# A change to a kernel

A Trainium2 kernel in raw Bass. Each change is traced through the code before it is run; then its result is given, and at the end why.

## The inputs

From the reference program:

~~~python
D_MODEL = 1024
BATCH = 1
SEQ = 256
DEPTH = 1
RET_HEADS = 4
RET_QK_DIM = 64
RET_V_DIM = 128
RET_CHUNK = 128
RET_WIDTH = RET_HEADS * RET_V_DIM
MOBA_HEADS = 8
MOBA_HEAD_DIM = 64
MOBA_WIDTH = MOBA_HEADS * MOBA_HEAD_DIM
MOBA_BLOCK = 256
MOBA_TOPK = 3
MOBA_QBLOCK = 64
REL_BUCKETS = 32
REL_MAX_DIST = 128
D_FF = -(-8 * D_MODEL // (3 * 256)) * 256
MIX_WIDTH = RET_WIDTH + MOBA_WIDTH
IN_COLS = 2 * RET_HEADS * RET_QK_DIM + 2 * RET_WIDTH + 3 * MOBA_WIDTH
EPS = 1e-6
ROPE_BASE = 10000.0
kernel_name = "hybrid_retention_moba_sandwich_block"
_drawn_inputs = setup_inputs
def setup_inputs(seed: int = 0) -> dict:
    key = jax.random.key(seed)
    ks = jax.random.split(key, 12)
    f32 = jnp.float32
    def w(k, shape, fan_in):
        return jax.random.normal(k, shape, f32) * fan_in ** -0.5
    def gain(k):
        return 1.0 + 0.02 * jax.random.normal(k, (DEPTH, D_MODEL), f32)
    return {
        "x": jax.random.normal(ks[0], (BATCH, SEQ, D_MODEL), f32),
        "w_in": w(ks[1], (DEPTH, D_MODEL, IN_COLS), D_MODEL),
        "w_out": w(ks[2], (DEPTH, MIX_WIDTH, D_MODEL), MIX_WIDTH),
        "pre_mix_norm": gain(ks[3]),
        "post_mix_norm": gain(ks[4]),
        "pre_ffn_norm": gain(ks[5]),
        "post_ffn_norm": gain(ks[6]),
        "rel_bias": 0.5 * jax.random.normal(ks[7], (REL_BUCKETS, MOBA_HEADS), f32),
        "w_gate": w(ks[8], (DEPTH, D_MODEL, D_FF), D_MODEL),
        "w_up": w(ks[9], (DEPTH, D_MODEL, D_FF), D_MODEL),
        "w_down": w(ks[10], (DEPTH, D_FF, D_MODEL), D_FF),
    }
def setup_inputs(seed=0):
    import zlib
    import numpy as np
    out = dict(_drawn_inputs(seed))
    spreads = {}
    factors = {'post_mix_norm': 3.484, 'pre_ffn_norm': 3.235, 'post_ffn_norm': 4.753}
    for name, (base, spread) in spreads.items():
        noise = np.random.default_rng([zlib.crc32(name.encode()), seed]).standard_normal(out[name].shape)
        drawn = base * np.exp(spread * noise) if base else spread * noise
        out[name] = __import__('jax').numpy.asarray(drawn.astype(out[name].dtype))
    for name, factor in factors.items():
        out[name] = (out[name] * factor).astype(out[name].dtype)
    return out
~~~

## The kernel

This version passes the check below. Parts that the changes do not touch are left out, as marked.

~~~python
import math
from contextlib import ExitStack
import numpy as np
import concourse.bass as bass
from concourse import mybir
F32 = mybir.dt.float32
F32R = mybir.dt.float32r
BF16 = mybir.dt.bfloat16
ALU = mybir.AluOpType
ACT = mybir.ActivationFunctionType
AX_X = mybir.AxisListType.X
P = 128
D = 1024
S = 256
NT = S // P
NK = D // P
RH, RD, RV = 4, 64, 128
MH, MD = 8, 64
MB = MH * MD // P
IN_COLS = 2 * RH * RD + 2 * RH * RV + 3 * MH * MD
DFF = -(-8 * D // (3 * 256)) * 256
EPS = 1e-6
BUCKETS, MAX_DIST = 32, 128
CW = 512
UNIT = 1024
RQK_COL, RV_COL, RG_COL, MQ_COL, MK_COL, MV_COL = range(6)
ORDER = [MQ_COL, MK_COL, MV_COL, RQK_COL, RV_COL, RG_COL]
NG = IN_COLS // CW
UPG = NK * CW // UNIT
KPU = UNIT // CW
N_IN = NG * UPG
WOUT_K = [4, 5, 6, 7, 0, 1, 2, 3]
N_OUT = len(WOUT_K)
FG = 256
NF = DFF // FG
GU = NK * 2 * FG // UNIT
DN = FG * D // (P * UNIT)
PER = GU + DN
RAW = 6
RING = 8
DRING = 4
HALVED = 4
WARM = 10
LEAD = 4
LO_UNITS = {16: [], 17: [20], 18: [21], 19: [22, 23]}
MASKED = 1e30
REV = 2 * P + S // 2
Q_T, K_T, S0, RQK_T = 6, 9, 10, 18
PT_LAG, PV_LAG = 2, 3
RS_SLOT = {19: [0], 20: [1, 2], 21: [3]}
RS_BANK = [0, 0, 1, 0]
RPV_SLOT = {21: [0, 1], 22: [2, 3]}
MIX_T = 22
def backwards(ap):
    *outer, (step, n) = [list(d) for d in ap.ap]
    return bass.AP(ap.tensor, ap.offset + (n - 1) * step, [*outer, [-step, n]])
def hybrid_layer(nc, xt, x, g_post_mix, g_pre_ffn, g_post_ffn, rel_bias,
                 w_in, w_out, w_gu, w_dn, ident_c, rope_c, decay_c, bucket_c, bias_row, out):
    with ExitStack() as ctx:
        def sb(name, shape, dt=F32, scope=ctx):
            return scope.enter_context(nc.sbuf_tensor(name, shape, dt))
        def sem(name):
            return ctx.enter_context(nc.semaphore(name))
        raw = sb("raw", [P, RAW, UNIT])
        w_hi = sb("w_hi", [P, RING, UNIT], F32R)
        w_lo = sb("w_lo", [P, RING, UNIT], F32R)
        a_hi = sb("a_hi", [P, NK, S], F32R)
        a_lo = sb("a_lo", [P, NK, S], F32R)
        m_hi = sb("m_hi", [P, NK, S], F32R)
        m_lo = sb("m_lo", [P, NK, S], F32R)
        xs = sb("xs", [P, NT, D])
        xg = sb("xg", [P, NT, D])
        gm = sb("gm", [P, D])
        gp = sb("gp", [P, D])
        junk = sb("junk", [P, CW])
        rot_b = junk
        ident = sb("ident", [P, P])
        ms = sb("ms", [P, 4, NT, 2])
        va = sb("va", [P, 4, NT])
        rstd = sb("rstd", [P, 4, NT])
        nq = sb("nq", [P, NT])
        half = sb("half", [P, RH])
        warm = sb("warm", [P, RH])
        X_, MIX_, X1_, F_ = range(4)
        RET_ = 4
        FACTORS = [(what, t) for what in (X_, RET_, MIX_, X1_, F_) for t in range(NT)]
        with ExitStack() as attn:
# ... lines 88 to 96 left out
            with ExitStack() as early:
                qn = sb("qn", [P, NT, CW], scope=early)
                kn = sb("kn", [P, NT, CW], scope=early)
                xT = sb("xT", [P, NK + NK * S], scope=early)
                rel = sb("rel", [BUCKETS + 1, MH], scope=early)
                bucket = sb("bucket", [BUCKETS + 1, REV], scope=early)
# ... lines 103 to 127 left out
        bank01 = ctx.enter_context(nc.psum_tensor("bank01", [P, 2, CW], F32))
        bank23 = ctx.enter_context(nc.psum_tensor("bank23", [P, 2, CW], F32))
        bank45 = ctx.enter_context(nc.psum_tensor("bank45", [P, 2, CW], F32))
        bank67 = ctx.enter_context(nc.psum_tensor("bank67", [P, 2, CW], F32))
        pj = [bank01, bank23]
        wk = bank45
        po = bank67
        ro = bank01
        pm = [bank67, bank23]
        ph = bank45
        def pg(g):
            return bank45 if isinstance(g, int) and g == 1 else bank01
        def pt(g):
            return bank01 if isinstance(g, int) and g == 0 else bank45
        pf = [bank67, bank23]
        raw_half = [sem(f"raw_half{i}") for i in range(HALVED)]
        raw_loaded = [sem(f"raw_loaded{i}") for i in range(RAW)]
        warmed = sem("warmed")
        hi_half = sem("hi_half")
        lo_half = sem("lo_half")
        hi_ready = sem("hi_ready")
        lo_ready = sem("lo_ready")
        w_used = sem("w_used")
        d_used = sem("d_used")
        xt_loaded = [sem(f"xt_loaded{i}") for i in range(NK // KPU)]
        xt_first = sem("xt_first")
        x_loaded = [sem(f"x_loaded{t}") for t in range(NT)]
        gm_loaded = sem("gm_loaded")
        gp_loaded = sem("gp_loaded")
        gf_loaded = sem("gf_loaded")
        ident_loaded = sem("ident_loaded")
        rope_loaded = sem("rope_loaded")
        decay_loaded = sem("decay_loaded")
        rel_loaded = sem("rel_loaded")
        rel_one = sem("rel_one")
        brow_done = sem("brow_done")
        brow_ready = sem("brow_ready")
        brow_stored = sem("brow_stored")
        bias_loaded = sem("bias_loaded")
        x_hi = sem("x_hi")
        x_lo = sem("x_lo")
        sq_done = sem("sq_done")
        stat = sem("stat")
        var_ready = sem("var_ready")
        half_ready = sem("half_ready")
        rstd_ready = sem("rstd_ready")
        nq_ready = sem("nq_ready")
        proj_done = sem("proj_done")
        q_nat = sem("q_nat")
        k_nat = sem("k_nat")
        v_nat = sem("v_nat")
        rv_nat = sem("rv_nat")
        rot_ready = sem("rot_ready")
        gate_ready = sem("gate_ready")
        q_turned = sem("q_turned")
        k_turned = sem("k_turned")
        r_turned = sem("r_turned")
        qT_ready = sem("qT_ready")
        kT_ready = sem("kT_ready")
        kT_odd = sem("kT_odd")
        kz_zeroed = sem("kz_zeroed")
        rqz_zeroed = sem("rqz_zeroed")
        rT_ready = sem("rT_ready")
        s_done = sem("s_done")
        l_ready = sem("l_ready")
        p_ready = sem("p_ready")
        pt_done = sem("pt_done")
        pT_ready = sem("pT_ready")
        pv_done = sem("pv_done")
        rs_done = sem("rs_done")
        rs_ready = sem("rs_ready")
        ro_done = sem("ro_done")
        sq4_done = sem("sq4_done")
        ret_ready = sem("ret_ready")
        mix_ready = sem("mix_ready")
        mix_turned = sem("mix_turned")
        mhi_ready = sem("mhi_ready")
        mlo_ready = sem("mlo_ready")
        wm_done = sem("wm_done")
        xg_ready = sem("xg_ready")
        hg_ready = sem("hg_ready")
# ... lines 209 to 225 left out
        def gu_n(g, s):
            return N_IN + N_OUT + GU + PER * (g - 1) + s
        def dn_n(g, j):
            if isinstance(g, int) and g == NF - 1:
                return N_IN + N_OUT + GU + PER * g + j
            return N_IN + N_OUT + GU + PER * g + GU + j
        assert PER == RAW
        def gain(k):
            return xT[:, k:k + 1]
        def x_block(k):
            return xT[:, NK + k * S:NK + (k + 1) * S]
        def wait_x_block(eng, k):
            if k == 0:
                eng.wait_ge(xt_first, 16)
            elif k == 1 or k % KPU == 0:
                eng.wait_ge(xt_loaded[k // KPU], 16)
        def wait_raw(eng, n, rounds=0):
            eng.wait_ge(raw_loaded[n % RAW], 16 * rounds + 16 * (n // RAW + 1))
        def wait_factor(eng, what, t):
            eng.wait_ge(rstd_ready, FACTORS.index((what, t)) + 1)
        def wait_projection(eng, group, t):
            if t == 0:
                eng.wait_ge(proj_done, group + 1)
            else:
                eng.wait_ge(w_used, UPG * (group + 1))
        def wait_mixer(eng, t, c):
            if (t, c) == (1, 1):
                eng.wait_ge(w_used, N_IN + N_OUT)
            else:
                eng.wait_ge(wm_done, 2 * t + c + 1)
        def wait_gate_up(eng, g, t):
            if t == 0:
                eng.wait_ge(gu_done, g + 1)
            else:
                eng.wait_ge(w_used, GU * g + (N_IN + N_OUT + GU))
        def wait_down(eng, g, t):
            if t == 0:
                eng.wait_ge(dn_done, g + 1)
            else:
                eng.wait_ge(d_used, DN * g + DN)
        block = ctx.enter_context(nc.Block())
        @block.sync
        def _(sp):
            def load(n, slot, src):
                if not (isinstance(n, int) and n < RAW):
                    sp.wait_ge(lo_ready, n - RAW + 1)
                sp.dma_start(raw[:, slot, :], src).then_inc(raw_loaded[slot], 16)
            def load_x(k0, k1, done):
                a, b = (NK + k0 * S if k0 else 0), NK + k1 * S
                sp.dma_start(xT[:, a:b], xt[:, a:b]).then_inc(done, 16)
            for n in range(N_IN):
                if 5 <= n < 5 + NT:
                    sp.dma_start(xs[:, n - 5, :], x[(n - 5) * P:(n - 4) * P, :]).then_inc(x_loaded[n - 5], 16)
                if n == 6:
                    sp.dma_start(ident[:, :], ident_c).then_inc(ident_loaded, 16)
                if n < HALVED:
                    for i in range(KPU):
                        sp.dma_start(raw[:, n, i * CW:(i + 1) * CW], w_in[n][:, i * CW:(i + 1) * CW]
                                     ).then_inc(raw_half[n] if i == 0 else raw_loaded[n], 16)
                        if n == 0:
                            load_x(i, i + 1, xt_first if i == 0 else xt_loaded[0])
                        elif i == 0:
                            load_x(KPU * n, KPU * (n + 1), xt_loaded[n])
                elif n < NK // KPU:
                    load_x(KPU * n, KPU * (n + 1), xt_loaded[n])
                    load(n, n % RAW, w_in[n])
                else:
                    load(n, n % RAW, w_in[n])
                if n == 12:
                    sp.dma_start(rope[:, :, :, :], rope_c).then_inc(rope_loaded, 16)
                if n == 15:
                    sp.dma_start(decay[:, :, :], decay_c).then_inc(decay_loaded, 16)
                if n == 16:
                    sp.dma_start(gp[:, :], g_pre_ffn.broadcast_to([P, D])).then_inc(gp_loaded, 16)
                if n == 18:
                    sp.dma_start(gm[:, :], g_post_mix.broadcast_to([P, D])).then_inc(gm_loaded, 16)
            for i in range(N_OUT):
                load(N_IN + i, (N_IN + i) % RAW, w_out[i])
            base = N_IN + N_OUT
            for s in range(GU):
                load(base + s, (base + s) % RAW, w_gu[s])
            def group(g, n0):
                for s in range(GU):
                    load(gu_n(g, s), (n0 + s) % RAW, w_gu[GU * g + s])
                for j in range(DN):
                    load(dn_n(g - 1, j), (n0 + GU + j) % RAW, w_dn[DN * (g - 1) + j])
            group(1, gu_n(1, 0))
            group(2, gu_n(2, 0))
            sp.wait_ge(gu_done, 1)
            sp.dma_start(gf[:, :], g_post_ffn.broadcast_to([P, D])).then_inc(gf_loaded, 16)
            with sp.Fori(3, NF - 1, 2) as g:
                group(g, gu_n(3, 0))
                group(g + 1, gu_n(4, 0))
            for j in range(DN):
                load(dn_n(NF - 1, j), dn_n(NF - 1, j) % RAW, w_dn[DN * (NF - 1) + j])
            for t in range(NT):
                for c in range(2):
                    sp.wait_ge(res_ready, 2 * t + c + 1)
                    sp.dma_start(out[t * P:(t + 1) * P, c * CW:(c + 1) * CW],
                                 res[:, t, c * CW:(c + 1) * CW]).then_inc(out_stored, 16)
            sp.wait_ge(out_stored, 16 * 2 * NT)
        @block.gpsimd
        def _(pool):
            def factor(i):
                what, t = FACTORS[i]
                src = rms4[:, t, :] if what == RET_ else va[:, what, t:t + 1]
                dst = rs4[:, t, :] if what == RET_ else rstd[:, what, t:t + 1]
                pool.wait_ge(var_ready, i + 1)
                pool.tensor_tensor(dst, src, half[:, 0:src.shape[1]], ALU.pow).then_inc(rstd_ready, 1)
# ... lines 335 to 342 left out
            pool.wait_ge(brow_ready, 1)
            pool.dma_start(bias_row, brow[:, :]).then_inc(brow_stored, 16)
            for i in range(NT):
                factor(i)
            pool.wait_ge(brow_stored, 16)
            pool.wait_ge(x_lo, NK)
            pool.dma_start(bias[:, :, :], bass.AP(bias_row.tensor, 0, [[1, P], [REV, MH], [1, S]])
                           ).then_inc(bias_loaded, 16)
            pool.wait_ge(k_turned, NT)
            pool.wait_ge(rstd_ready, NT)
            for odd in range(2):
                rows = slice(64 - 64 * odd, 128 - 64 * odd)
                pool.memset(rqz[rows, odd:RH:2, :], 0.0).then_inc(rqz_zeroed, 1)
                pool.wait_ge(rqz_zeroed, odd + 1)
            for what in (RET_, MIX_):
                for t in range(NT):
                    factor(FACTORS.index((what, t)))
            for c in range(2):
                cols = slice(c * CW, (c + 1) * CW)
                pool.wait_ge(mixn_ready, c + 1)
                pool.tensor_tensor(xs[:, 0, cols], xs[:, 0, cols], mix[:, 0, cols], ALU.add
                                   ).then_inc(x1_ready[0], 1)
            for t in range(NT):
                factor(FACTORS.index((X1_, t)))
            for t in range(NT):
                factor(FACTORS.index((F_, t)))
        @block.scalar
        def _(act):
            def hi_in(n):
                wait_raw(act, n)
                if n >= RING:
                    act.wait_ge(w_used, n - RING + 1)
                act.activation(w_hi[:, n % RING, :], raw[:, n % RAW, :], ACT.Copy).then_inc(hi_ready, 1)
            squared = [0]
            def squares(what, t, c, src):
                if squared[0]:
                    act.wait_ge(sq_done, squared[0])
                squared[0] += 1
                act.activation(junk[:, 0:CW], src, ACT.Square, scale=1.0 / math.sqrt(D),
                               accum_out=ms[:, what, t, c:c + 1]).then_inc(sq_done, 1)
            act.dma_start(bucket[:, :], bucket_c).then_inc(rel_loaded, 16)
            act.dma_start(rel[0:BUCKETS, :], rel_bias).then_inc(rel_loaded, 16)
            act.wait_ge(half_ready, 1)
            act.activation(warm[:, :], half[:, :], ACT.Copy).then_inc(warmed, 1)
            for i in range(NK // KPU):
                for k in range(KPU * i, KPU * (i + 1)):
                    if i < HALVED:
                        cols = slice(k % KPU * CW, (k % KPU + 1) * CW)
                        if k % KPU == 0:
                            act.wait_ge(raw_half[i], 16)
                        else:
                            wait_raw(act, i)
                        act.activation(w_hi[:, i, cols], raw[:, i, cols], ACT.Copy
                                       ).then_inc(hi_half if k % KPU == 0 else hi_ready, 1)
                    wait_x_block(act, k)
                    act.activation(a_hi[:, k, :], x_block(k), ACT.Copy, scale=gain(k)).then_inc(x_hi, 1)
            def rows_out(dst, group, scale, done):
                for t in range(NT):
                    wait_projection(act, group, t)
                    act.activation(dst[:, t, :], pj[group % 2][:, t, :], ACT.Copy,
                                   scale=scale(t)).then_inc(done, 1)
            def turned_out(dst, src, turned, done, order=lambda ap: ap):
                for t in range(NT):
                    act.wait_ge(turned, t + 1)
                    act.activation(dst[:, :, t * P:(t + 1) * P],
                                   order(src[:, t, :].rearrange("p (b i) -> p b i", i=P)), ACT.Copy
                                   ).then_inc(done, 1)
            def r_x(t):
                return rstd[:, X_, t:t + 1]
            for u in range(N_IN):
                if 0 <= u - (S0 + 1) < MH:
                    h = u - (S0 + 1)
                    act.wait_ge(l_ready, h + 1)
                    for t, (a, b) in enumerate([(0, P), (P, 3 * P)]):
                        act.activation(pr[:, h % 3, a:b], pr[:, h % 3, a:b], ACT.Exp,
                                       bias=lmin[:, t, h:h + 1], scale=-1.0,
                                       accum_out=esum[:, t, h:h + 1]).then_inc(p_ready, 1)
                if u == Q_T + 1:
                    turned_out(qT, wk, q_turned, qT_ready, order=backwards)
                if u == K_T + 1:
                    for t in range(NT):
                        act.wait_ge(k_turned, t + 1)
                        act.activation(kz[0:64, 0:MH:2, t * P:(t + 1) * P],
                                       wk[0:64, t, :].rearrange("p (b i) -> p b i", i=P), ACT.Copy
                                       ).then_inc(kT_ready, 1)
                if u == UPG:
                    act.wait_ge(nq_ready, 1)
                    wait_factor(act, X_, NT - 1)
                    rows_out(qn, 0, lambda t: nq[:, t:t + 1], q_nat)
                if u == 2 * UPG:
                    rows_out(kn, 1, r_x, k_nat)
                if u == 3 * UPG:
                    rows_out(v, 2, r_x, v_nat)
                hi_in(u + LEAD)
                if u == 0:
                    act.wait_ge(brow_done, 1)
# ... lines 439 to 478 left out
            def mixer_squares(t, c):
                wait_mixer(act, t, c)
                squares(MIX_, t, c, pm[t][:, c, :])
            def a_hi_part(t, c):
                act.wait_ge(hg_turned, 2 * t + c + 1)
                act.activation(a_hi[:, 4 * c:4 * c + 4, t * P:(t + 1) * P],
                               ph[:, c, :].rearrange("p (b i) -> p b i", i=P), ACT.Copy
                               ).then_inc(ahi_ready, 1)
            def x1_squares(t):
                for c in range(2):
                    act.wait_ge(x1_ready[t], c + 1)
                    squares(X1_, t, c, xs[:, t, c * CW:(c + 1) * CW])
# ... lines 491 to 496 left out
            def hi_gu(g, s, g0):
                n0 = gu_n(g0, s)
                wait_raw(act, n0, g - g0)
                a0 = N_IN + N_OUT + GU * g0 + s
                act.wait_ge(w_used, N_IN + N_OUT + GU * g + s - RING + 1)
                act.activation(w_hi[:, a0 % RING, :], raw[:, n0 % RAW, :], ACT.Copy).then_inc(hi_ready, 1)
            def hi_dn(g, j, g0):
                n0 = dn_n(g0, j)
                wait_raw(act, n0, g - g0)
                if not (isinstance(g, int) and DN * g + j < DRING):
                    act.wait_ge(d_used, DN * g + j - DRING + 1)
                act.activation(d_hi[:, (DN * g0 + j) % DRING, :], raw[:, n0 % RAW, :], ACT.Copy
                               ).then_inc(hi_ready, 1)
            def silu(g, t):
                wait_gate_up(act, g, t)
                if not (isinstance(g, int) and g == 0):
                    act.wait_ge(hid_ready[t], g)
                act.activation(sil[:, t, :], pg(g)[:, t, 0:FG], ACT.Silu, scale=rstd[:, X1_, t:t + 1]
                               ).then_inc(sil_ready[t], 1)
            def h_hi_part(g, t):
                act.wait_ge(h_turned[t], g + 1)
                if not (isinstance(g, int) and g == 0):
                    wait_down(act, g - 1, t)
                act.activation(h_hi[:, t, :, :], pt(g)[:, t, 0:FG].rearrange("p (b i) -> p b i", i=P),
                               ACT.Copy).then_inc(hhi_ready[t], 1)
            def group(g, g0, more=True):
                if g0 > 1:
                    h_hi_part(g - 1, 1)
                ahead = 1 if g0 == 1 else GU - 1
                if more:
                    for s in range(ahead):
# ... lines 528 to 538 left out
                h_hi_part(g, 0)
            hi_gu(1, 0, 1)
            a_hi_part(1, 0)
            hi_gu(1, 1, 1)
            a_hi_part(1, 1)
            x1_squares(0)
            hi_gu(1, 2, 1)
            hi_gu(1, 3, 1)
            wait_factor(act, X1_, 0)
            silu(0, 0)
            x1_squares(1)
            wait_factor(act, X1_, 1)
            silu(0, 1)
            for j in range(DN):
                hi_dn(0, j, 0)
            group(1, 1)
            with act.Fori(2, NF - 2, 2) as g:
                group(g, 2)
                group(g + 1, 3)
            group(NF - 1, NF - 1, more=False)
            h_hi_part(NF - 1, 1)
            for t in range(NT):
                for c in range(2):
                    act.wait_ge(f_done, 2 * t + c + 1)
                    squares(F_, t, c, pf[t][:, c, :])
        @block.vector
        def _(dve):
            steps = [0]
            def small(ins):
                steps[0] += 1
                ins.then_inc(stat, 1)
                dve.wait_ge(stat, steps[0])
            def lo_in(n):
                dve.wait_ge(hi_ready, n + 1)
                dve.tensor_tensor(w_lo[:, n % RING, :], raw[:, n % RAW, :],
                                  w_hi[:, n % RING, :].bitcast(F32), ALU.subtract).then_inc(lo_ready, 1)
            def factor(what, t, squared):
                dve.wait_ge(sq_done, squared)
                dve.tensor_scalar(va[:, what, t:t + 1], ms[:, what, t, 0:1], ms[:, what, t, 1:2], EPS,
                                  ALU.add, ALU.add).then_inc(var_ready, 1)
            for i in range(NK // KPU):
                for k in range(KPU * i, KPU * (i + 1)):
                    if i < HALVED:
                        cols = slice(k % KPU * CW, (k % KPU + 1) * CW)
                        dve.wait_ge(hi_half if k % KPU == 0 else hi_ready, i + 1)
                        dve.tensor_tensor(w_lo[:, i, cols], raw[:, i, cols], w_hi[:, i, cols].bitcast(F32),
                                          ALU.subtract).then_inc(lo_half if k % KPU == 0 else lo_ready, 1)
                    wait_x_block(dve, k)
                    dve.wait_ge(x_hi, k + 1)
                    dve.scalar_tensor_tensor(out=a_lo[:, k, :], in0=x_block(k), scalar=gain(k),
                                             in1=a_hi[:, k, :].bitcast(F32), op0=ALU.mult,
                                             op1=ALU.subtract).then_inc(x_lo, 1)
            def rotary(t):
                half = RD // 2
                r = rstd[:, X_, t:t + 1]
                src = pj[1][:, t, :].rearrange("p (n d) -> p n d", d=half)
                halves = pj[1][:, t, :].rearrange("p (n a d) -> p n a d", a=2, d=half)
                turned = rot_b[:, :].rearrange("p (n a d) -> p n a d", a=2, d=half)
                def table(i, n):
                    return rope[:, t, i:i + 1, :].broadcast_to([P, n, half])
                wait_projection(dve, 3, t)
                dve.scalar_tensor_tensor(out=rot[:, t, :].rearrange("p (n d) -> p n d", d=half), in0=src,
                                         scalar=r, in1=table(0, 4 * RH), op0=ALU.mult, op1=ALU.mult)
                dve.scalar_tensor_tensor(out=turned[:, :, 0, :], in0=halves[:, :, 1, :], scalar=r,
                                         in1=table(2, 2 * RH), op0=ALU.mult, op1=ALU.mult)
                small(dve.scalar_tensor_tensor(out=turned[:, :, 1, :], in0=halves[:, :, 0, :], scalar=r,
                                               in1=table(1, 2 * RH), op0=ALU.mult, op1=ALU.mult))
                dve.tensor_tensor(rot[:, t, :], rot[:, t, :], rot_b[:, :], ALU.add).then_inc(rot_ready, 1)
                dve.wait_ge(rot_ready, t + 1)
            def logits(h):
                dve.wait_ge(s_done, h + 1)
                if h >= 3:
                    dve.wait_ge(pt_done, h - 2)
                for t, (a, b) in enumerate([(0, P), (P, 3 * P)]):
                    ins = dve.tensor_tensor_reduce(out=pr[:, h % 3, a:b], in0=wk[:, 0, a:b],
                                                   in1=bias[:, h, P - t * P:S], scale=1.0,
                                                   scalar=3.0e38, op0=ALU.add, op1=ALU.min,
                                                   accum_out=lmin[:, t, h:h + 1])
                ins.then_inc(l_ready, 1)
            for u in range(N_IN):
                if u == K_T:
                    for t in range(NT):
                        dve.wait_ge(k_turned, t + 1)
                        dve.tensor_copy(kz[64:P, 1:MH:2, t * P:(t + 1) * P],
                                        wk[64:P, t, :].rearrange("p (b i) -> p b i", i=P)
                                        ).then_inc(kT_odd, 1)
                if 0 <= u - (S0 + 1) < MH:
                    if u == S0 + 1:
                        dve.wait_ge(bias_loaded, 16)
# ... lines 628 to 644 left out
                if u == NT:
                    wait_factor(dve, X_, NT - 1)
                    dve.tensor_scalar(nq[:, :], rstd[:, X_, :], -1.0 / math.sqrt(MD), None, ALU.mult
                                      ).then_inc(nq_ready, 1)
                for h in RS_SLOT.get(u - 1, []):
                    if h == 0:
                        dve.wait_ge(decay_loaded, 16)
                    dve.wait_ge(rs_done, h + 1)
                    dve.tensor_tensor(rs[:, h, :], wk[:, RS_BANK[h], 0:3 * P], decay[:, h, :], ALU.mult
                                      ).then_inc(rs_ready, 1)
                if u == S0 + PV_LAG + MH:
# ... lines 656 to 658 left out
                    for t in range(NT):
                        dve.tensor_tensor(mix[:, t, CW:D].rearrange("p (h e) -> p h e", e=MD),
                                          po[:, t, :].rearrange("p (h e) -> p h e", e=MD),
                                          erec[:, t, :].unsqueeze(2).broadcast_to([P, MH, MD]),
                                          ALU.mult).then_inc(mix_ready, 1)
                if u > S0 + PT_LAG + MH:
                    lo_in(u + LEAD)
                if u == MIX_T:
                    dve.wait_ge(gp_loaded, 16)
                    for t in range(NT):
                        dve.wait_ge(x_loaded[t], 16)
                        dve.tensor_tensor(xg[:, t, :], xs[:, t, :], gp[:, :], ALU.mult
                                          ).then_inc(xg_ready, 1)
                if u == MIX_T + 1:
# ... lines 673 to 678 left out
                    for t in range(NT):
                        dve.wait_ge(sq4_done, t + 1)
                        small(dve.tensor_reduce(rms4[:, t, :],
                                                ret[:, t, :].rearrange("p (h e) -> p h e", e=RV),
                                                AX_X, ALU.add))
                        dve.tensor_scalar(rms4[:, t, :], rms4[:, t, :], EPS, None, ALU.add
                                          ).then_inc(var_ready, 1)
                    for t in range(NT):
                        wait_factor(dve, RET_, t)
                        dve.tensor_tensor(ret[:, t, :].rearrange("p (h e) -> p h e", e=RV),
                                          ro[:, t, :].rearrange("p (h e) -> p h e", e=RV),
                                          rs4[:, t, :].unsqueeze(2).broadcast_to([P, RH, RV]),
                                          ALU.mult).then_inc(ret_ready, 1)
            for t in range(NT):
                dve.wait_ge(gate_ready, t + 1)
                dve.wait_ge(ret_ready, t + 1)
                dve.tensor_tensor(mix[:, t, 0:CW], ret[:, t, :], gate[:, t, :], ALU.mult
                                  ).then_inc(mix_ready, 1)
            for n in range(N_IN + LEAD, N_IN + N_OUT):
                lo_in(n)
            dve.wait_ge(gm_loaded, 16)
            dve.wait_ge(xg_ready, NT)
            dve.tensor_tensor(gp[:, :], gm[:, :], gp[:, :], ALU.mult).then_inc(xg_ready, 1)
            for t, b in ((0, 1), (1, 0)):
                dve.wait_ge(mhi_ready, NT + t + 1)
# ... lines 704 to 709 left out
            def scaled(t):
                if t == 0:
                    dve.wait_ge(xg_ready, NT + 1)
                for c in range(2):
                    cols = slice(c * CW, (c + 1) * CW)
                    if c == 0:
                        dve.wait_ge(sq_done, 5 + 2 * t)
                    else:
                        if t == 1:
                            a_lo_part(0, 0)
                        factor(MIX_, t, 6 + 2 * t)
                        if t == 1:
                            a_lo_part(0, 1)
                    dve.tensor_tensor(mix[:, t, cols], pm[t][:, c, :], gp[:, cols], ALU.mult
                                      ).then_inc(mixg_ready, 1)
                wait_factor(dve, MIX_, t)
                dve.wait_ge(mixg_ready, 2 * t + 2)
                for c in range(2):
                    cols = slice(c * CW, (c + 1) * CW)
                    dve.scalar_tensor_tensor(out=xg[:, t, cols], in0=mix[:, t, cols],
                                             scalar=rstd[:, MIX_, t:t + 1], in1=xg[:, t, cols],
                                             op0=ALU.mult, op1=ALU.add).then_inc(hg_ready, 1)
            def a_lo_part(t, c):
                dve.wait_ge(ahi_ready, 2 * t + c + 1)
                dve.tensor_tensor(a_lo[:, 4 * c:4 * c + 4, t * P:(t + 1) * P],
                                  ph[:, c, :].rearrange("p (b i) -> p b i", i=P),
                                  a_hi[:, 4 * c:4 * c + 4, t * P:(t + 1) * P].bitcast(F32), ALU.subtract
                                  ).then_inc(alo_ready, 1)
            def residual(t):
                for c in range(2):
                    cols = slice(c * CW, (c + 1) * CW)
                    dve.scalar_tensor_tensor(out=mix[:, t, cols], in0=pm[t][:, c, :],
                                             scalar=rstd[:, MIX_, t:t + 1], in1=gm[:, cols],
                                             op0=ALU.mult, op1=ALU.mult).then_inc(mixn_ready, 1)
            dve.wait_ge(gm_loaded, 16)
            scaled(0)
            scaled(1)
            def lo_gu(g, s, g0):
                n0 = gu_n(g0, s)
                slot = (N_IN + N_OUT + GU * g0 + s) % RING
                dve.wait_ge(hi_ready, gu_n(g, s) + 1)
                dve.tensor_tensor(w_lo[:, slot, :], raw[:, n0 % RAW, :], w_hi[:, slot, :].bitcast(F32),
                                  ALU.subtract).then_inc(lo_ready, 1)
            def lo_dn(g, j, g0):
                n0 = dn_n(g0, j)
                slot = (DN * g0 + j) % DRING
                dve.wait_ge(hi_ready, dn_n(g, j) + 1)
                dve.tensor_tensor(d_lo[:, slot, :], raw[:, n0 % RAW, :], d_hi[:, slot, :].bitcast(F32),
                                  ALU.subtract).then_inc(lo_ready, 1)
            def hidden(g, t):
                dve.wait_ge(sil_ready[t], g + 1)
                if not (isinstance(g, int) and g == 0):
                    dve.wait_ge(h_turned[t], g)
                dve.scalar_tensor_tensor(out=hid[:, t, :], in0=pg(g)[:, t, FG:2 * FG],
                                         scalar=rstd[:, X1_, t:t + 1], in1=sil[:, t, :],
                                         op0=ALU.mult, op1=ALU.mult).then_inc(hid_ready[t], 1)
            def h_lo_part(g, t):
                dve.wait_ge(hhi_ready[t], g + 1)
                dve.tensor_tensor(h_lo[:, t, :, :], pt(g)[:, t, 0:FG].rearrange("p (b i) -> p b i", i=P),
                                  h_hi[:, t, :, :].bitcast(F32), ALU.subtract).then_inc(hlo_ready[t], 1)
            def group(g, g0, more=True):
                if g0 > 1:
                    h_lo_part(g - 1, 1)
                ahead = 1 if g0 == 1 else GU - 1
                if more:
                    for s in range(ahead):
# ... lines 776 to 812 left out
            for t in range(NT):
                for c in range(2):
                    cols = slice(c * CW, (c + 1) * CW)
                    if c == 0:
                        dve.wait_ge(sq_done, 13 + 2 * t)
                    else:
                        factor(F_, t, 14 + 2 * t)
                    dve.tensor_tensor(res[:, t, cols], pf[t][:, c, :], gf[:, cols], ALU.mult
                                      ).then_inc(res_part, 1)
                wait_factor(dve, F_, t)
                dve.wait_ge(res_part, 2 * t + 2)
                for c in range(2):
                    cols = slice(c * CW, (c + 1) * CW)
                    dve.scalar_tensor_tensor(out=res[:, t, cols], in0=res[:, t, cols],
                                             scalar=rstd[:, F_, t:t + 1], in1=xs[:, t, cols],
                                             op0=ALU.mult, op1=ALU.add).then_inc(res_ready, 1)
        @block.tensor
        def _(pe):
            def product(acc, hi, lo, wh, wl, first, last):
                pe.matmul(acc, hi, wh, start=first, stop=False)
                pe.matmul(acc, hi, wl, start=False, stop=False)
                return pe.matmul(acc, lo, wh, start=False, stop=last)
            def tile(t):
                return slice(t * P, (t + 1) * P)
            def turn(dst, src, blocks, done):
                for b in range(blocks):
                    ins = pe.transpose(dst[:, b * P:(b + 1) * P], src[:, b * P:(b + 1) * P], ident[:, :])
                ins.then_inc(done, 1)
            ones = nc.const_aps.tensor(1.0, (P, CW), BF16)
            for _ in range(WARM):
                pe.matmul(bank67[:, 0, :], ones[:, 0:P], ones, start=True, stop=True)
            def bias_row_product():
                pe.wait_ge(rel_one, 1)
                pe.wait_ge(rel_loaded, 32)
                pe.matmul(wk[0:MH, 0, 0:REV], rel[:, :], bucket[:, :], start=True, stop=True
                          ).then_inc(brow_done, 1)
            def first_unit(u):
                for i in range(KPU):
                    k, cols = KPU * u + i, slice(i * CW, (i + 1) * CW)
                    pe.wait_ge(hi_half if i == 0 else hi_ready, u + 1)
                    pe.wait_ge(x_hi, k + 1)
                    for t in range(NT):
                        pe.matmul(pj[0][:, t, :], a_hi[:, k, tile(t)], w_hi[:, u, cols],
                                  start=(k == 0), stop=False)
                    pe.wait_ge(lo_half if i == 0 else lo_ready, u + 1)
                    for t in range(NT):
                        pe.matmul(pj[0][:, t, :], a_hi[:, k, tile(t)], w_lo[:, u, cols],
                                  start=False, stop=False)
                    pe.wait_ge(x_lo, k + 1)
                    for t in range(NT):
                        ins = pe.matmul(pj[0][:, t, :], a_lo[:, k, tile(t)], w_hi[:, u, cols],
                                        start=False, stop=(k == NK - 1))
                        if t == 0 and k == NK - 1:
                            ins.then_inc(proj_done, 1)
                    if k == 0:
                        bias_row_product()
                ins.then_inc(w_used, 1)
            for u in range(N_IN):
                g, s = divmod(u, UPG)
                if u < HALVED:
                    first_unit(u)
                else:
                    pe.wait_ge(lo_ready, u + 1)
                for t in range(0 if u < HALVED else NT):
                    if s == 0:
                        if g == 2:
                            pe.wait_ge(q_nat, t + 1)
                        if g == 3:
                            pe.wait_ge(k_nat, t + 1)
                        if g == 4:
                            pe.wait_ge(v_nat, t + 1)
                        if g == 5:
                            pe.wait_ge(rT_ready, 3 * (t + 1))
                    for i in range(KPU):
                        k = KPU * s + i
                        if g == 0 and t == 0:
                            pe.wait_ge(x_lo, k + 1)
                        ins = product(pj[g % 2][:, t, :], a_hi[:, k, tile(t)], a_lo[:, k, tile(t)],
                                      w_hi[:, u % RING, i * CW:(i + 1) * CW],
                                      w_lo[:, u % RING, i * CW:(i + 1) * CW],
                                      first=(k == 0), last=(k == NK - 1))
                    if s == UPG - 1 and t == 0:
                        ins.then_inc(proj_done, 1)
# ... lines 896 to 908 left out
                if 0 <= u - S0 < MH:
                    h = u - S0
                    b = h // 2
                    if h == 0:
                        pe.wait_ge(kz_zeroed, 2)
                        pe.wait_ge(kT_ready, NT)
                        pe.wait_ge(kT_odd, NT)
                    else:
                        pe.wait_ge(l_ready, h)
                    pe.matmul(wk[:, 0, 0:P], qT[:, b, tile(0)], kz[:, h, tile(0)], start=True, stop=True)
# ... lines 919 to 940 left out
                for h in RS_SLOT.get(u, []):
# ... lines 942 to 946 left out
                    elif h == 2:
                        pe.wait_ge(pT_ready, MH)
                    else:
                        pe.wait_ge(rs_ready, 1 if h == 1 else 2)
                    pe.matmul(wk[:, RS_BANK[h], 0:2 * P], rk[:, b, tile(0)], rqz[:, h, :],
                              start=True, stop=True)
# ... lines 953 to 963 left out
                if u == MIX_T:
                    for t, b in ((0, 1), (1, 0)):
                        pe.wait_ge(mix_ready, t + 1)
                        pe.wait_ge(rs_ready, 3 if b else 4)
                        turn(wk[:, b, :], mix[:, t, CW:D], 4, mix_turned)
            def mixer(t, part, c, between=None):
                for i in range(4 * part, 4 * part + 4):
                    k, n = WOUT_K[i], N_IN + i
# ... lines 972 to 995 left out
            def turn_scaled(t, c):
                pe.wait_ge(hg_ready, 2 * t + c + 1)
                if t == 1:
                    pe.wait_ge(alo_ready, c + 1)
                turn(ph[:, c, :], xg[:, t, c * CW:(c + 1) * CW], 4, hg_turned)
            mixer(1, 1, 0).then_inc(wm_done, 1)
            mixer(1, 1, 1, between=lambda: turn_scaled(0, 0))
            turn_scaled(0, 1)
            def gate_up(g, t, g0, hook=None):
                if not (isinstance(g, int) and g <= 1):
                    pe.wait_ge(hid_ready[t], g)
                for s in range(GU):
                    a0 = N_IN + N_OUT + GU * g0 + s
                    if t == 0:
                        pe.wait_ge(lo_ready, (gu_n(g, s) if g0 else N_IN + N_OUT + s) + 1)
                    for i in range(KPU):
                        k = KPU * s + i
                        if g0 == 0 and k % 4 == 0:
                            pe.wait_ge(alo_ready, 2 * t + k // 4 + 1)
                        ins = product(pg(g)[:, t, :], a_hi[:, k, tile(t)], a_lo[:, k, tile(t)],
                                      w_hi[:, a0 % RING, i * CW:(i + 1) * CW],
                                      w_lo[:, a0 % RING, i * CW:(i + 1) * CW],
                                      first=(k == 0), last=(k == NK - 1))
                    if t == 1:
                        ins.then_inc(w_used, 1)
# ... lines 1021 to 1024 left out
            def turn_hidden(g, t):
                pe.wait_ge(hid_ready[t], g + 1)
                if not (isinstance(g, int) and g == 0):
                    pe.wait_ge(hlo_ready[t], g)
                turn(pt(g)[:, t, :], hid[:, t, :], DN, h_turned[t])
# ... lines 1030 to 1048 left out
            def first_hidden(s):
                if s == 1:
                    for t in range(NT):
                        turn_hidden(0, t)
            def group(g, g0):
                for t in range(NT):
                    gate_up(g, t, g0, hook=first_hidden if g0 == 1 and t == 1 else None)
                down(g - 1, 0, g0 - 1)
                for t in range(NT):
                    turn_hidden(g, t)
                down(g - 1, 1, g0 - 1)
            def scaled_hook(s):
                if s >= 2:
                    turn_scaled(1, s - 2)
# ... lines 1063 to 1071 left out
def _bucket(n):
    exact = BUCKETS // 2
    far = exact + (np.log(np.maximum(n, 1).astype(np.float32) / np.float32(exact))
                   / np.float32(math.log(MAX_DIST / exact)) * np.float32(BUCKETS - exact)).astype(np.int32)
    return np.where(n < exact, n, np.minimum(far, BUCKETS - 1))
def _constants():
    ident = np.eye(P, dtype=np.float32)
    half = RD // 2
    inv = np.float32(10000.0) ** (-np.arange(half, dtype=np.float32) / np.float32(half))
    ang = (np.arange(S, dtype=np.float32)[:, None] * inv[None, :]).astype(np.float32).astype(np.float64)
    rope = np.stack([np.cos(ang), np.sin(ang), -np.sin(ang)], 1).astype(np.float32)
    rope = np.ascontiguousarray(rope.reshape(NT, P, 3, half).transpose(1, 0, 2, 3))
    log_gamma = np.log1p(-np.exp(np.linspace(math.log(1.0 / 32), math.log(1.0 / 512), RH)))
    j = np.arange(P)[:, None]
    dist = np.concatenate([np.arange(S)[None, :] - j, np.arange(P)[None, :] - j], 1)
    decay = np.where(dist >= 0, np.exp(np.maximum(dist, 0)[None] * log_gamma[:, None, None]), 0.0) * RD ** -0.5
    decay = np.ascontiguousarray(decay.transpose(1, 0, 2)).astype(np.float32)
    n = S - 1 - np.arange(REV)
# ... lines 1090 to 1094 left out
def _laid_out(i):
    def a(name):
        return np.asarray(i[name])
# ... lines 1098 to 1101 left out
    return {
        "xt": np.concatenate([a("pre_mix_norm")[0].reshape(NK, P).T,
                              x.T.reshape(NK, P, S).transpose(1, 0, 2).reshape(P, NK * S)], 1),
        "x": x,
        "g_post_mix": a("post_mix_norm"),
# ... lines 1107 to 1109 left out
        "w_in": w_in.transpose(3, 0, 2, 1, 4).reshape(N_IN, P, UNIT),
        "w_out": a("w_out")[0].reshape(NK, P, D)[WOUT_K],
        "w_gu": np.stack([gate, up], 4).transpose(3, 0, 2, 1, 4, 5).reshape(NF * GU, P, UNIT),
        "w_dn": a("w_down")[0].reshape(NF * DN, P, D),
    }
def kernel(**inputs):
    import concourse.bacc as bacc
    from concourse.bass_utils import run_bass_kernel_spmd
    arrays = {k: np.ascontiguousarray(v) for k, v in {**_laid_out(inputs), **_constants()}.items()}
    nc = bacc.Bacc("TRN2", target_bir_lowering=False, num_devices=1)
    args = {k: nc.dram_tensor(f"in_{k}", v.shape, mybir.dt.from_np(v.dtype), kind="ExternalInput").ap()
            for k, v in arrays.items()}
    args["bias_row"] = nc.dram_tensor("bias_row", (MH, REV), F32, kind="Internal").ap()
    args["out"] = nc.dram_tensor("out", (S, D), F32, kind="ExternalOutput").ap()
    hybrid_layer(nc, **args)
    r = run_bass_kernel_spmd(nc, [{f"in_{k}": v for k, v in arrays.items()}], core_ids=[0])
    return r.results[0]["out"].reshape(1, S, D)
~~~

## The check

Each version is built for the chip and then run in the instruction-level simulator with its race detector on. The run must end, and the outputs must be finite and agree with the reference within bounds. A version can fail by a data race, a semaphore race, a deadlock, NaN or inf, wrong values, a read of memory that it has not written, or a refusal by the build. The simulator fills memory that was never written with NaN and refuses most reads of bytes that still belong to an earlier tile. The race detector takes semaphore waits and drains, with what follows from them, as order. Queue order serves between TensorE's matmuls and transposes, except in the row-tile case below; on another engine it does not order a compute instruction's write after an earlier compute instruction's read, whatever the distance. It also counts as data races, when nothing orders them, two engines on one PSUM bank and 32-partition quadrant, reads included; two matmuls from different row tiles of one tiling mode into one bank and quadrant; and two Pool instructions in which different Q7 cores both read or both write the same 16 partitions, the cores being counted from each operand's start partition. A wait on an engine's compute instruction covers its earlier compute instructions. Most reads of SBUF or PSUM bytes last written under another tensor's name are refused, padding included.

## Change 1, to the kernel above

~~~diff
--- before.py
+++ after.py
@@ -40,7 +40,7 @@
 RING = 8
 DRING = 4
 HALVED = 4
-WARM = 10
+WARM = 9
 LEAD = 4
 LO_UNITS = {16: [], 17: [20], 18: [21], 19: [22, 23]}
 MASKED = 1e30
@@ -165,6 +165,7 @@
         brow_stored = sem("brow_stored")
         bias_loaded = sem("bias_loaded")
         x_hi = sem("x_hi")
+        x_first = sem("x_first")
         x_lo = sem("x_lo")
         sq_done = sem("sq_done")
         stat = sem("stat")
@@ -283,7 +284,8 @@
                         sp.dma_start(raw[:, n, i * CW:(i + 1) * CW], w_in[n][:, i * CW:(i + 1) * CW]
                                      ).then_inc(raw_half[n] if i == 0 else raw_loaded[n], 16)
                         if n == 0:
-                            load_x(i, i + 1, xt_first if i == 0 else xt_loaded[0])
+                            if i == 1:
+                                load_x(1, 2, xt_loaded[0])
                         elif i == 0:
                             load_x(KPU * n, KPU * (n + 1), xt_loaded[n])
                 elif n < NK // KPU:
@@ -380,6 +382,7 @@
                 squared[0] += 1
                 act.activation(junk[:, 0:CW], src, ACT.Square, scale=1.0 / math.sqrt(D),
                                accum_out=ms[:, what, t, c:c + 1]).then_inc(sq_done, 1)
+            act.dma_start(xT[:, 0:NK + S], xt[:, 0:NK + S]).then_inc(xt_first, 16)
             act.dma_start(bucket[:, :], bucket_c).then_inc(rel_loaded, 16)
             act.dma_start(rel[0:BUCKETS, :], rel_bias).then_inc(rel_loaded, 16)
             act.wait_ge(half_ready, 1)
@@ -394,6 +397,8 @@
                             wait_raw(act, i)
                         act.activation(w_hi[:, i, cols], raw[:, i, cols], ACT.Copy
                                        ).then_inc(hi_half if k % KPU == 0 else hi_ready, 1)
+                    if k == 0:
+                        continue
                     wait_x_block(act, k)
                     act.activation(a_hi[:, k, :], x_block(k), ACT.Copy, scale=gain(k)).then_inc(x_hi, 1)
             def rows_out(dst, group, scale, done):
@@ -576,6 +581,8 @@
                 dve.wait_ge(sq_done, squared)
                 dve.tensor_scalar(va[:, what, t:t + 1], ms[:, what, t, 0:1], ms[:, what, t, 1:2], EPS,
                                   ALU.add, ALU.add).then_inc(var_ready, 1)
+            wait_x_block(dve, 0)
+            dve.tensor_scalar(a_hi[:, 0, :], x_block(0), gain(0), None, ALU.mult).then_inc(x_first, 1)
             for i in range(NK // KPU):
                 for k in range(KPU * i, KPU * (i + 1)):
                     if i < HALVED:
@@ -583,8 +590,11 @@
                         dve.wait_ge(hi_half if k % KPU == 0 else hi_ready, i + 1)
                         dve.tensor_tensor(w_lo[:, i, cols], raw[:, i, cols], w_hi[:, i, cols].bitcast(F32),
                                           ALU.subtract).then_inc(lo_half if k % KPU == 0 else lo_ready, 1)
-                    wait_x_block(dve, k)
-                    dve.wait_ge(x_hi, k + 1)
+                    if k == 0:
+                        dve.wait_ge(x_first, 1)
+                    else:
+                        wait_x_block(dve, k)
+                        dve.wait_ge(x_hi, k)
                     dve.scalar_tensor_tensor(out=a_lo[:, k, :], in0=x_block(k), scalar=gain(k),
                                              in1=a_hi[:, k, :].bitcast(F32), op0=ALU.mult,
                                              op1=ALU.subtract).then_inc(x_lo, 1)
@@ -850,7 +860,10 @@
                 for i in range(KPU):
                     k, cols = KPU * u + i, slice(i * CW, (i + 1) * CW)
                     pe.wait_ge(hi_half if i == 0 else hi_ready, u + 1)
-                    pe.wait_ge(x_hi, k + 1)
+                    if k == 0:
+                        pe.wait_ge(x_first, 1)
+                    else:
+                        pe.wait_ge(x_hi, k)
                     for t in range(NT):
                         pe.matmul(pj[0][:, t, :], a_hi[:, k, tile(t)], w_hi[:, u, cols],
                                   start=(k == 0), stop=False)
~~~

### Trace

1. The hunks in order.
 - `WARM` goes from 10 to 9: PE warm-up matmuls into `bank67[:, 0, :]`.
 - New semaphore `x_first`.
 - SP: for `n == 0` only `load_x(1, 2, xt_loaded[0])` remains, at `i == 1`. The load of `xT[:, 0:NK + S]` leaves this queue.
 - ACT: a new first `act.dma_start(xT[:, 0:NK + S], xt[:, 0:NK + S])`, incrementing `xt_first` by 16.
 - ACT loop: `if k == 0: continue` drops ACT's `wait_x_block(act, 0)` and its write of `a_hi[:, 0, :]`, with that `x_hi` increment.
 - DVE: before its loop, `wait_x_block(dve, 0)` and a `tensor_scalar` writing `a_hi[:, 0, :]`, incrementing `x_first`.
 - DVE loop: `k == 0` waits `x_first >= 1`; other `k` wait `x_hi >= k`.
 - PE `first_unit`: the same replacement of waits.

2. WARM. The loop issues 9 matmuls, each with `start=True, stop=True`, into a bank that later products start afresh. No index or semaphore depends on the count. This closes.

3. `x_hi` counts. ACT now increments for `k = 1..7`, seven times, with `NK = 8`. Trip `k = 1`: ACT raises it to 1, and DVE and PE wait for 1. Trip `k = 4`: the value is 4, the wait 4. Trip `k = 7`: the value is 7, the wait 7. The printed waits on `x_hi` are only those two, and both are changed. Pool waits `x_lo >= NK`, and DVE still increments `x_lo` for all eight `k`. The counts agree.

4. `x_first` and deadlock. DVE's first instruction waits `xt_first >= 16`. ACT issues that DMA as its first action, before `act.wait_ge(half_ready, 1)`, so nothing holds it. DVE writes `a_hi[:, 0, :]` and raises `x_first` to 1. DVE's own `k == 0` step waits for it before reading `a_hi[:, 0, :]` as `in1`. PE waits for it before the matmul with `a_hi[:, 0, tile(t)]`. DVE's `k == 0` turn then needs `hi_half >= 1`, which ACT raises after `raw_half[0]`, with no dependence on DVE. There is no cycle.

5. Operand legality of the new DVE instruction. `x_block(0)` is `xT[:, 8:264]`, 256 columns; `gain(0)` is a `[P, 1]` pointer scalar at column 0; both are fp32 in SBUF, starting at partition 0. The output is `a_hi[:, 0, :]`, 256 F32R elements in SBUF. VectorE may read a `[P, 1]` operand per partition by the Trainium skill's page on the VectorE. DVE already writes the F32R tensor `a_lo` from the same sources. Values follow the split of high part and remainder: `a_lo` subtracts the stored `a_hi` from the same product. Nothing is refused here on the printed lines.

6. Who writes `xT`, and who reads it. The ACT-issued DMA covers columns 0 to 263: the eight gains in columns 0 to 7 and block 0 in columns 8 to 263. `load_x(1, 2, xt_loaded[0])` has `k0 = 1`, so `a = 8 + 256 = 264` and `b = 520`: block 1 alone, without any gain. The loads for `n = 1, 2, 3` begin at `NK + 2 * n * S`, so they carry blocks only as well. Therefore every gain column is written by the one DMA that increments `xt_first`.

7. DVE reads of gains. DVE waits `xt_first >= 16` ahead of its loop, so `gain(0)` to `gain(7)` are ordered for DVE in all later trips. This closes.

8. ACT reads of gains. At `k = 1` ACT runs `act.activation(a_hi[:, k, :], x_block(k), ACT.Copy, scale=gain(k))`, so it reads `xT[:, 1:2]`. Which wait covers the DMA that writes that column? `wait_x_block(act, 1)` takes the branch `k == 1 or k % KPU == 0` and waits `xt_loaded[0] >= 16`, which is block 1 alone. Before the change ACT ran `wait_x_block(act, 0)` first, which waited `xt_first`; the new `continue` stands ahead of that call and skips it. No other ACT trip names `xt_first`: in `wait_x_block`, `k = 2, 4, 6` wait `xt_loaded[1..3]`, and `k = 3, 5, 7` wait nothing.

9. Could the order come indirectly? Before `k = 1` ACT waits `half_ready`, `raw_half[0]`, `raw_loaded[0]` and `xt_loaded[0]`. The last three are increments of SP DMAs, and SP issues those first loads without waiting on anything (`n < RAW`, and none of them waits on DVE). `half_ready` is raised in lines left out; the printed DVE start holds no such increment before its wait, and the first printed use of `half` is Pool's. The printed code gives no path from `xt_first` into ACT before `k = 1`: the waits that follow it go from DVE to PE, and ACT waits on neither inside this loop.

10. Could ACT's own queue give the order, since ACT issued the DMA? The Trainium skill's DMA page puts the ordering in the completion semaphore: data has landed once the full increment has arrived, and the issuing engine must wait on it. Issuing a DMA does not hold a later ACTIVATE back. The check likewise takes semaphore waits and drains as order. So the DMA write of `xT[:, 1:2]` and the ACTIVATE that reads it are unordered, and likewise for `gain(2)` to `gain(7)`.

11. What would the values be? In time the DMA moves 264 columns and is issued first on its queue, while ACT at `k = 1` waits for the second half of weight unit 0. The gain probably has landed by then, so NaN from unwritten bytes is less likely than a report of the missing order.

12. Remaining places. ACT's later `a_hi_part` rewrites `a_hi` blocks 0 to 3, after `hg_turned` from PE, whose products that read `a_hi[:, 0, :]` stand earlier on PE; PE had waited `x_first`. Later PE projections read `a_hi[:, 0, :]` after the same wait. `rel_loaded` still gets its two increments of 16 against PE's wait for 32. These close.

13. Weighing. Counts, operands and the new handshake on `a_hi[:, 0, :]` hold. The one fault is that skipping `k == 0` on ACT also removed its only wait on `xt_first`, which guarded all the gain columns. It is absent on every schedule. The forecast is a data race on `xT` between the ACT-issued DMA and the ACTIVATE at `k = 1`; a read of unwritten bytes ranks second, should the transfer be late.

Verdict before the run: it fails with a data race (chance of passing: 5 in 100).

### Result

The version failed with a data race.

~~~text
RaceCondition: Single-core race (core 0)
READ(xT) without proper synchronization with prior op WRITE(xT) that updates xt_first to 16, but this READ only waited on xt_first >= 0. The prior op is SDMA packets on HWDGE queue of Activation (qActDynamicHW) engines 0,1,2,3,4,5,6,7,8,9,10,11,12,13,14,15 (#0 on engine 0).
Prior Instruction I-354 : ACT DMACopy out=[dt.float32@xT_set:[[2056, 128], [1, 264]]] in=[dt.float32@in_xt_set:[[2056, 128], [1, 264]]] queue=qActDynamicHW mode=Copy oob_is_err=True cce_op=AluOpType.bypass single_packet=False ant_dge_precooked=True  update:S[xt_first]+=16
Current Instruction I-364 : ACT Activation wait:S[xt_loaded0]>=16 out=[dt.float32r@a_hi_set+256:[[2048, 128], [1, 256]]] in=[dt.float32@xT_set+264:[[2056, 128], [1, 256]], 0, dt.float32@xT_set+1:[[2056, 128], [1, 1]], 0] func=ActivationFunctionType.Copy  update:S[x_hi]++1
~~~

## Trying a fix

Steps 8 and 9 found this: I-354 is the ACT-issued 264-column load raising `xt_first` to 16. I-364 is ACT's activation at `k = 1`; its read at `xT_set+1` is `gain(1)`, and its wait names only `xt_loaded0`.

~~~diff
--- before.py
+++ after.py
@@ -399,4 +399,5 @@
                                        ).then_inc(hi_half if k % KPU == 0 else hi_ready, 1)
                     if k == 0:
+                        wait_x_block(act, k)
                         continue
                     wait_x_block(act, k)
~~~

ACT again waits for `xt_first` to reach 16 before `k = 1`, which orders all its later gain reads after the load. ACT issued that load earlier, so the wait cannot deadlock, and the counts of `x_hi` and `x_first` stay as traced. DVE still writes block 0. The remaining risk is a second fault behind the first, likely in left-out reuse of `xT` or in rounding of the new `a_hi` write. Chance of passing: 90 in 100.

The patched version passed the check.

The run confirms that ACT's restored wait on `xt_first` orders the gain reads; the patched version was not run on a chip. The patch cures the fault with the `k == 0` work still on DVE. ACT's second-half cast of unit 0 now waits for that load again. A wait on `xt_first` just before the `k == 1` activation would also give the order and leave that cast free of it; that variant was not run. The forecast's second fault in left-out lines was a guess; none appeared.

## Why change 1 failed

The deciding rule is the Trainium skill's, on its page about DMA: data has landed once the full increment has arrived, and sharing the queue is no substitute for a wait on it. The ACTIVATE that reads a gain must therefore come after that increment, by a wait on ACT or by an order that follows from another engine's wait. Before the change, ACT's `wait_x_block(act, 0)` gave this order for every gain. A chip could read stale gains if the transfer were late; no run shows whether it would be.

The trace in hindsight. The forecast was right. Step 8 decided it: the `continue` "stands ahead of that call and skips it". Step 6 gave the column ranges, and steps 9 and 10 excluded an indirect order and the queue. These steps hold.

Step 9 rests partly on left-out lines, since the increment of `half_ready` is not printed; the message settles that no order came from there. Step 11 is a guess about timing, marked as such, and no run measures it. The unwritten read ranked second in step 13 was not reported; the patched version waits for the DMA first, so it does not have that read.

To carry over. When a loop trip is skipped because its work moves to another engine, check whether a wait inside that trip also guarded data read by later trips, such as gain columns loaded along with the first block.
